# A change to a kernel

A Trainium2 kernel in raw Bass. Each change is traced through the code before it is run; then its result is given, and at the end why.

## The inputs

From the reference program:

~~~python
D_MODEL = 1024
BATCH = 1
SEQ = 512
DEPTH = 2
HEAD_DIM = 64
D_MIX = D_MODEL
DN_HEADS = 6
DN_WIDTH = DN_HEADS * HEAD_DIM
FX_HEADS = 6
FX_WIDTH = FX_HEADS * HEAD_DIM
POOL_GROUPS = 4
POOL_WIDTH = D_MIX - DN_WIDTH - FX_WIDTH
POOL_GROUP_DIM = POOL_WIDTH // POOL_GROUPS
POOL_WINDOWS = (2, 4, 8, 16)
CONV_WIDTH = 4
DN_CHUNK = 64
FX_BLOCK = 128
D_FF = 2816
N_EXPERTS = 8
TOP_K = 2
D_FF_EXPERT = 1536
N_DENSE = (DEPTH + 1) // 2
N_MOE = DEPTH // 2
EPS = 1e-6
N_IN = 4 * DN_WIDTH + 2 * DN_HEADS + 3 * FX_WIDTH + FX_HEADS + POOL_WIDTH
F32 = jnp.float32
DEPTH_2 = 1
CHUNK = 64
N_MEM = 256
A_HEADS = 8
A_HEAD_DIM = 64
A_WIDTH = A_HEADS * A_HEAD_DIM
DECAY_LORA = 64
AAA_LORA = 64
GATE_LORA = 128
LNX_EPS = 64e-5
B_BLOCKS = 8
B_WIDTH = 512
B_BLOCK_DIM = B_WIDTH // B_BLOCKS
B_CONV = 4
LRU_C = 8.0
X_HEADS = 4
X_HEAD_DIM = D_MODEL // X_HEADS
FFN_CONV = 3
NORM_EPS = 1e-6
RWKV_COLS = 3 * A_WIDTH + DECAY_LORA + AAA_LORA + GATE_LORA
_drawn_inputs = setup_inputs
def setup_inputs(seed=0):
    out = dict(first_inputs(seed))
    for name, value in second_inputs(seed + 1).items():
        if name != "x":
            out[name + "_2"] = value
    return out
def setup_inputs(seed=0):
    import zlib
    import numpy as np
    out = dict(_drawn_inputs(seed))
    spreads = {}
    factors = {'fx_qnorm': 3.849,
     'fx_knorm': 3.444,
     'b_in_2': 2.725,
     'k_k_2': 8.0,
     'k_a_2': 3.254,
     'lnx_g_2': 4.09,
     'lnx_b_2': 8.0,
     'conv_b_b_2': 3.892,
     'b_rg_a_2': 8.0,
     'b_rg_x_2': 8.0,
     'norm_x_g_2': 8.0,
     'norm_mem_g_2': 7.849,
     'ffn_conv_b_2': 33.618,
     'norm_ffn_g_2': 8.0}
    for name, (base, spread) in spreads.items():
        noise = np.random.default_rng([zlib.crc32(name.encode()), seed]).standard_normal(out[name].shape)
        drawn = base * np.exp(spread * noise) if base else spread * noise
        out[name] = __import__('jax').numpy.asarray(drawn.astype(out[name].dtype))
    for name, factor in factors.items():
        out[name] = (out[name] * factor).astype(out[name].dtype)
    return out
~~~

## The kernel

This version passes the check below. Parts that the changes do not touch are left out, as marked.

~~~python
import math
from contextlib import ExitStack
import concourse.bass as bass
from concourse import mybir
F32 = mybir.dt.float32
F32R = mybir.dt.float32r
ALU = mybir.AluOpType
ACT = mybir.ActivationFunctionType
AX = mybir.AxisListType
P = 128
T = 512
D = 1024
DT = D // P
TT = T // P
HD = 64
# ... lines 16 to 24 left out
        self.columns = {}
# ... lines 26 to 31 left out
def turn_identity(m, pe, out, n):
    for _ in range(n):
        pe.transpose(out, m.ident[:, :], m.ident[:, :])
# ... lines 35 to 38 left out
    def sb(self, name, shape, dt=F32):
        self.tensors += 1
        return self.enter_context(self.nc.sbuf_tensor(f"{self.what}_{self.tensors}_{name}", shape, dt))
    def banks(self):
        return self.m.all_banks
    def sem(self, name):
        s = self.m.free_sems.pop() if self.m.free_sems else self.nc.alloc_semaphore(f"{name}_{self.what}_{len(self.sems)}")
        self.sems.append(s)
        return s
# ... lines 48 to 55 left out
class Part:
    def __init__(self, sync=None, gpsimd=None, tensor=None, scalar=None, vector=None, start=None, first_tap=None, taps=None,
                 squares=None, sums=None, root=None, scaled=None, steps=None, opened=None):
        self.sync, self.gpsimd, self.tensor, self.scalar, self.vector = sync, gpsimd, tensor, scalar, vector
        self.start, self.first_tap, self.taps, self.squares, self.sums = start, first_tap, taps, squares, sums
        self.root, self.scaled, self.steps, self.opened = root, scaled, steps, opened
# ... lines 62 to 93 left out
    total = sum(len(names) * n for names, _, n, _, _ in params)
    stages = -(-total // P)
    m.early = Early(m, EARLY_AT)
    m.ident = persist.sb("ident", [P, P])
    m.ones = persist.sb("ones", [P, P])
# ... lines 99 to 111 left out
        ps = ph.banks()
        zeroed, filled, const, masked = ph.sem("zeroed"), ph.sem("filled"), ph.sem("const"), ph.sem("masked")
        x_landed = [ph.sem(f"x_landed{t}") for t in range(TT)]
        turned, copied_even, copied_odd = ph.sem("turned"), ph.sem("copied_even"), ph.sem("copied_odd")
        block = ph.enter_context(nc.Block())
        places, at = [], 0
# ... lines 118 to 182 left out
    def __init__(self, m, ph, ps, x, gain, hi, lo, n=T, full=None, rstd=None, keep=None):
# ... lines 184 to 255 left out
        self.tiles, self.hi, self.lo = tiles, hi, lo
# ... lines 257 to 293 left out
        self.rooted, self.scaled, self.rounded, self.done = (ph.sem(f"z_{n}") for n in ("rooted", "scaled", "rounded", "done"))
# ... lines 295 to 297 left out
        act.activation(self.logs, self.logs, ACT.Exp, scale=-0.5).then_inc(self.rooted, 1)
# ... lines 299 to 325 left out
        kt, width, at = sources[0].shape[1], sum(src.shape[2] for src in sources), 0
# ... lines 327 to 336 left out
        self.after, self.tiles_a_group = after, tiles_a_group
# ... lines 338 to 347 left out
        tiles = self.half(q)
# ... lines 349 to 355 left out
    pairs = groups // 2
# ... lines 357 to 376 left out
        ps = ph.banks()
        landed = [[ph.sem(f"landed{s}{q}") for q in range(2)] for s in range(2)]
        first = first and first(ph, ps[:, 7:8])
        rounded, split, full, taken = (ph.sem(s) for s in ("rounded", "split", "full", "taken"))
# ... lines 381 to 392 left out
        at = [[0, 0], [0, 0]]
# ... lines 394 to 401 left out
        def place(j, i, k):
            job = jobs[j]
            slot = (group0[j] + k) % 2
            return slot, i * 2 + (group0[j] + k), [
                i * (16 * job.loads[q]) + (land0[j][slot][q] + 16 * job.loads[q] * (k // 2 + 1)) for q in range(2)]
        def bank(j, k):
            return 4 * ((group0[j] + k) % 2)
# ... lines 409 to 450 left out
        def walk(eng, split_group, empty, before, then, at_first, after_second, extra, opened=None):
# ... lines 452 to 683 left out
    scaled, silu_done, h_done, h_rounded = (ph.sem(n) for n in ("scaled", "silu_done", "h_done", "h_rounded"))
# ... lines 685 to 713 left out
    gate, up, down = m.ins["ffn_gate"][0], m.ins["ffn_up"][0], m.ins["ffn_down"][0]
    half = 11
# ... lines 716 to 725 left out
    m.before = persist.sb("before", [P, CH])
# ... lines 727 to 736 left out
    for base, step, mult in ((0, 1, -HD), (HD - 1, -1, HD)):
# ... lines 738 to 745 left out
    def step(ins):
        nonlocal n
        n += 1
        ins.then_inc(done, 1)
        pool.wait_ge(done, n)
    def keep(view, base, pattern, mult, op=ALU.is_ge, fill=0.0):
        step(pool.affine_select(out=view, in_=view, compare_op=op, fill=fill, base=base, pattern=pattern,
                                channel_multiplier=mult))
# ... lines 754 to 756 left out
        for half in halves:
# ... lines 758 to 760 left out
    for half in halves:
# ... lines 762 to 768 left out
        for half in halves:
# ... lines 770 to 778 left out
    H, pairs = r.heads, r.heads // 2
# ... lines 780 to 784 left out
        ps = ph.banks()
# ... lines 786 to 973 left out
    pairs = r.heads // 2
# ... lines 975 to 978 left out
        ps = ph.banks()
# ... lines 980 to 1098 left out
def turn_part(m, ph, ps, pairs, n=T, banks=8):
    nt = n // P
    tiles = [(src, dst, tile) for src, dst, k in pairs for tile in range(k)]
    turned, kept = ph.sem("turned"), ph.sem("kept")
# ... lines 1103 to 1109 left out
    def vector(dve):
        for k, (_, dst, tile) in enumerate(tiles):
            dve.wait_ge(turned, k + 1)
            dve.tensor_copy(dst[:, :, tile * P:(tile + 1) * P],
                            ps[:, k % banks, 0:n].rearrange("p (t n) -> p t n", t=nt)).then_inc(kept, 1)
    return Part(tensor=tensor, vector=vector)
def turn_phase(m, pairs, n=T):
# ... lines 1117 to 1134 left out
    return Job(groups, nf, load, hi if hi is not None else m.act_hi, lo if lo is not None else m.act_lo, dve, n=more.get("n", T))
def add_job(m, w, ps, nf=2):
# ... lines 1137 to 1156 left out
        ps = ph.banks()
# ... lines 1158 to 1160 left out
        rounded, split, full, taken = (ph.sem(s) for s in ("rounded", "split", "full", "taken"))
# ... lines 1162 to 1167 left out
        N = len(halves)
        bank = lambda g: 4 * (g % 2)
        early_landed = m.early.sent
        landed_by, total = [], [0, 0, 0]
# ... lines 1172 to 1301 left out
    sq_q, sq_k, spare = three(s["a_flat"][:, :]), three(s["z_flat"][:, :]), three(s["bd_flat"][:, :])
# ... lines 1303 to 1308 left out
    row = [ph.sb(f"row{q}", [P, T]) for q in range(2)]
# ... lines 1310 to 1314 left out
    (tap, conv, silu, squared, summed, logged, rooted, normed) = (
        ph.sem(n) for n in ("tap", "conv", "silu", "squared", "summed", "logged", "rooted", "normed"))
    (fsquared, fsummed, flogged, frooted, fnormed) = (
        ph.sem(n) for n in ("fsquared", "fsummed", "flogged", "frooted", "fnormed"))
    g_act, g_dve, rows_done, spread, made, turned, kept = (
        ph.sem(n) for n in ("g_act", "g_dve", "rows_done", "spread", "made", "turned", "kept"))
# ... lines 1321 to 1323 left out
    consts, landed, pooled, p_full, p_kept = (ph.sem(n) for n in ("consts", "landed", "pooled", "p_full", "p_kept"))
# ... lines 1325 to 1377 left out
    def keep(act, n, dst, p, bank=7):
# ... lines 1379 to 1499 left out
    steps = [0]
    def step(dve, ins):
        steps[0] += 1
        ins.then_inc(pooled, 1)
        dve.wait_ge(pooled, steps[0])
    def means(dve, j):
        src, into, other = xp[:, j], spare[:, 0], spare[:, 1]
# ... lines 1507 to 1514 left out
        for rows, total in ((slice(0, HD), into), (slice(HD, P), src)):
# ... lines 1516 to 1594 left out
    def turn(pe, src, p, bank=7):
# ... lines 1596 to 1664 left out
    return Part(sync=sync, gpsimd=gpsimd, scalar=scalar, vector=vector, tensor=tensor, start=start)
def forget_attention_part(m, ph, ps, r, fx, masked):
    H, PIECES = 6, 6 * TT
    q, k, v, v_tok, o_t, q_even, k_even = fx.q, fx.k, fx.v, fx.v_tok, fx.o, fx.q_even, fx.k_even
    prob, prob_t = (m.nc.alloc_sbuf_tensor_at(m.name(n), [P, DT, T], F32, offset=at) for n, at in (("prob", m.hi_at), ("prob_t", m.lo_at)))
    top, total = ph.sb("top", [P, 2, TT]), ph.sb("total", [P, 2, TT])
    v_turned, v_kept, even_copied, even_own, odd_own, odd_keys = (
        ph.sem(s) for s in ("v_turned", "v_kept", "even_copied", "even_own", "odd_own", "odd_keys"))
    scored, causal, topped, exped, inverse, normed, turned, kept, out_full, out_kept = (
        ph.sem(s) for s in ("scored", "causal", "topped", "exped", "inverse", "normed", "turned", "kept", "out_full", "out_kept"))
# ... lines 1675 to 1752 left out
    def scalar(act, n):
        if n == -2:
            copy_even(act, 0)
        if n == -1:
            for p in range(3):
# ... lines 1758 to 1763 stand in the diff
            if h >= 2:
                act.wait_ge(turned, TT * (h - 1))
                act.wait_ge(normed, TT * (h - 1))
            w = (i + 1) * P
            act.activation(prob[:, TT * (h % 2) + i, 0:w], ps[:, 4 + n % 2, 0:w], ACT.Exp, bias=top[:, h % 2, i:i + 1],
                           accum_out=total[:, h % 2, i:i + 1]).then_inc(exped, 1)
# ... lines 1770 to 1778 left out
                copy_even(act, p)
# ... lines 1780 to 1791 stand in the diff
            last = ps[:, 4 + n % 2, i * P:(i + 1) * P]
            dve.tensor_tensor(last, last, m.causal[:, :], ALU.add).then_inc(causal, 1)
            dve.wait_ge(causal, n + 1)
            if n >= 2 * TT:
                dve.wait_ge(exped, n - 2 * TT + 1)
            dve.tensor_reduce(top[:, h % 2, i:i + 1], ps[:, 4 + n % 2, 0:(i + 1) * P], AX.X, ALU.max, negate=True).then_inc(topped, 1)
        if n > LAG + 2 and (n - LAG - 2) % (2 * TT) == 0:
            pair = (n - LAG - 2) // (2 * TT) - 1
            dve.wait_ge(out_full, pair + 1)
            dve.tensor_copy(o_t[:, pair, :], ps[:, 7, :]).then_inc(out_kept, 1)
    part = Part(gpsimd=gpsimd, tensor=tensor, scalar=scalar, vector=vector)
    part.STEPS = PIECES + LAG + 3
    part.exped, part.kept, part.out_kept, part.PIECES, part.PAIRS = exped, kept, out_kept, PIECES, H // 2
    return part
def dn_core_phase(m, layer, r, fx, ready, then):
    nc = m.nc
    pairs, L = 3, 6
    with Phase(m, "core") as ph:
# ... lines 1810 to 1812 left out
        own = lambda p, k: (x, xt)[k][0:HD, p].rearrange("p k t n -> p (k t n)")
        ps = ph.banks()
# ... lines 1815 to 1817 left out
        low, exped = ph.sem("low"), ph.sem("exped")
# ... lines 1819 to 1823 left out
        weighed, squared, summed, logged, rounded, split = (
# ... lines 1825 to 1869 left out
        def _(pe):
# ... lines 1871 to 1963 left out
            for c in range(NCH):
                t, o = c // 2, (c % 2) * CH
                if c == 0:
# ... lines 1967 to 1974 stand in the diff
                if c == NCH - 1:
                    break
                attention.tensor(pe, SCAN + 2 * c)
# ... lines 1978 to 1985 stand in the diff
                attention.tensor(pe, SCAN + 2 * c + 1)
# ... lines 1987 to 2180 left out
            r.last = s.sb("last", [P, 3, NCH])
# ... lines 2182 to 2211 left out
EXPERTS = 8
QUAD = P // 4
SLOTS = P + QUAD
ITEMS = (2 * T + EXPERTS * (SLOTS - 1)) // SLOTS
ITEM_COLS = 16
PICKED = 2 * P
ROUTE_AT = 181_248
class Route:
    EARLY = 6
    GAIN = "norm2_1"
    def __init__(self, m):
# ... lines 2223 to 2225 left out
        self.squared, self.added, self.weighted = (m.nc.alloc_semaphore(f"route_{n}") for n in ("squared", "added", "weighted"))
# ... lines 2227 to 2243 left out
        def vector(dve, j, group):
            if group >= 1:
                dve.wait_ge(job.taken, job.base + group)
                for k in (2 * group - 2, 2 * group - 1):
                    self.weigh(dve, k)
# ... lines 2249 to 2251 left out
        return Part(tensor=lambda pe, j, group, f: None, scalar=scalar, vector=vector, gpsimd=gpsimd)
def route_phase(m, route, x_tok, x_rows, place, lists, table, slots, spare, piece):
    nc = m.nc
    E, N = EXPERTS, ITEM_COLS
    assert ITEMS <= N
    with Phase(m, "route") as ph:
        h, acc = route.h, route.ring[:, 0, :]
        w = m.early.view(DT, E)
        w_landed = m.early.sent
        root_tok, length_tok, no_root = ph.sb("root_tok", [P, TT]), ph.sb("length_tok", [P, TT]), ph.sb("no_root", [P, 1])
        logits, prob, chosen = (ph.sb(n, [P, TT, E]) for n in ("logits", "prob", "chosen"))
        top = ph.sb("top", [P, TT])
        above, ties, lower = (ph.sb(n, [P, TT, E, E]) for n in ("above", "ties", "lower"))
        ints, more_ints = ph.sb("ints", [P, P], mybir.dt.int32), ph.sb("more_ints", [P, 4, QUAD], mybir.dt.int32)
        rows_i, first_i = ph.sb("rows_i", [P, N], mybir.dt.int32), ph.sb("first_i", [P, 1], mybir.dt.int32)
        own_i = ph.sb("own_i", [P, TT, N], mybir.dt.int32)
# ... lines 2268 to 2273 stand in the diff
        mine, shift, before = (ph.sb(n, [P, N]) for n in ("mine", "shift", "before"))
# ... lines 2275 to 2290 stand in the diff
        def _(pool):
            pool.iota(ints[:, :], [[1, P]], base=1, channel_multiplier=0).then_inc(consts, 1)
            pool.iota(more_ints[:, :, :], [[0, 4], [1, QUAD]], base=P + 1, channel_multiplier=0).then_inc(consts, 1)
            pool.iota(rows_i[:, :], [[1, N]], base=0, channel_multiplier=0).then_inc(consts, 1)
            pool.iota(first_i[:, :], [[0, 1]], base=0, channel_multiplier=1).then_inc(consts, 1)
            pool.iota(own_i[:, :, :], [[P, TT], [0, N]], base=0, channel_multiplier=1).then_inc(consts, 1)
# ... lines 2297 to 2305 left out
        def _(sp):
            for t in range(TT):
                sp.wait_ge(kept, 2 * t + 2)
                sp.dma_start(x_rows[t * P:(t + 1) * P, :], x_tok[:, t, :]).then_inc(stored, 16)
            sp.wait_ge(stored, 16 * TT)
        @block.scalar
        def _(act):
            for k in LATE:
                route.square(act, k)
# ... lines 2315 to 2320 stand in the diff
                    t, half = pieces[n]
                    act.wait_ge(turned, n + 1)
# ... lines 2323 to 2329 stand in the diff
            act.activation(chosen_t[0:E, :], ps[0:E, 7, :], ACT.Copy).then_inc(chosen_kept, 1)
            act.wait_ge(t_full, 3)
            act.wait_ge(filled, 5)
            act.activation(tall[PROB, :], ps[0:E, 1, :], ACT.Copy).then_inc(prob_kept, 1)
# ... lines 2334 to 2338 left out
        def _(pe):
            def turn(n):
# ... lines 2341 to 2343 left out
                for k in range(4):
                    last = pe.transpose(ps[:, 2 + n % RING, k * P:(k + 1) * P], h[:, 4 * half + k, t * P:(t + 1) * P], m.ident[:, :])
                last.then_inc(turned, 1)
            pe.wait_ge(m.early.landed, w_landed)
# ... lines 2348 to 2358 stand in the diff
            last.then_inc(summed, 1)
# ... lines 2360 to 2366 stand in the diff
                    last = pe.transpose(ps[0:E, b, t * P:(t + 1) * P], src[:, t, :], m.ident[:, :])
                last.then_inc(t_full, 1)
            pe.wait_ge(chosen_kept, 1)
            pe.matmul(ps[0:E, 7, :], m.upto[0:E, 0:E], chosen_t[0:E, :], start=True, stop=True).then_inc(nth_full, 1)
            pe.wait_ge(v_done, STEPS["tiles"])
# ... lines 2372 to 2377 stand in the diff
            for t in range(TT):
                last = pe.matmul(ps[:, 1, t * 3 * N:(t + 1) * 3 * N], tall[0:DEEP, t * P:(t + 1) * P],
                                 wide[0:DEEP, :, :].rearrange("p a n -> p (a n)"), start=True, stop=True)
            last.then_inc(made, 1)
            pe.matmul(ps[0:1, 7, 0:N], expert[0:E, :], wide[0:E, 0, :], start=True, stop=True)
            pe.matmul(ps[0:1, 7, N:N + 1], m.ones[0:E, 0:1], tiles[0:E, :], start=True, stop=True).then_inc(made, 1)
        @block.vector
        def _(dve):
            n = 0
            def step(ins):
                nonlocal n
                n += 1
                ins.then_inc(v_done, 1)
                dve.wait_ge(v_done, n)
            for k in LATE:
# ... lines 2393 to 2427 stand in the diff
            step(dve.tensor_reduce(chosen[:, :, :], above[:, :, :, :], AX.X, ALU.add))
            step(dve.tensor_scalar(chosen[:, :, :], chosen[:, :, :], 2.0, None, ALU.is_lt))
            dve.wait_ge(exped, 1)
            step(dve.tensor_tensor(prob[:, :, :], prob[:, :, :], chosen[:, :, :], ALU.mult))
            step(dve.tensor_reduce(top[:, :], prob[:, :, :], AX.X, ALU.add))
# ... lines 2433 to 2438 stand in the diff
            step(dve.tensor_reduce(tiles[0:E, :], more[0:E, :], AX.X, ALU.add))
# ... lines 2440 to 2445 stand in the diff
            step(dve.tensor_scalar(mine[0:E, :], item[0:E, :], end[0:E, :], None, ALU.is_lt))
            step(dve.tensor_scalar(before[0:E, :], item[0:E, :], begin[0:E, :], None, ALU.is_ge))
# ... lines 2448 to 2460 left out
def experts_phase(m, x_rows, y_rows, place, lists, table, slots, spare, piece, then):
    nc = m.nc
    PAIRS = 3
    A, B = 2 * PAIRS, 4
# ... lines 2465 to 2469 left out
        for half in group:
# ... lines 2471 to 2478 left out
    gate, up = (i_[n].rearrange("o e (k p) f -> p (o e) k f", p=P) for n in ("moe_gate", "moe_up"))
# ... lines 2480 to 2482 left out
    with Phase(m, "experts") as ph:
# ... lines 2484 to 2500 left out
        ps = ph.banks()
# ... lines 2502 to 2520 left out
        def _(sp):
            def load(i, v, e):
                c = v % U
                for q in range(2):
# ... lines 2525 to 2531 left out
                    else:
                        half, part = down_units[c - A]
# ... lines 2534 to 2723 left out
        def _(pe):
# ... lines 2725 to 2731 left out
            def turn_rows(n):
# ... lines 2733 to 2737 left out
                for d in range(DT):
                    last = pe.transpose(ps[:, 3, d * QUAD:(d + 1) * QUAD], xg_o[:, d * P:(d + 1) * P], m.ident[0:QUAD, 0:QUAD])
                last.then_inc(xg_turned, 1)
            pe.nop().then_inc(used, 2)
# ... lines 2742 to 2750 stand in the diff
                    pe.wait_ge(h_done, i * PAIRS + (j + 2))
                    pe.wait_ge(ht_done, i * PAIRS + (j + 1))
# ... lines 2753 to 2757 left out
                def rest_of_slots(v, x, first, begin, end):
                    kt = DT if v < A else 6
                    bank = 4 + (v % 2 if v < A else down_units[v - A][0])
# ... lines 2761 to 2768 left out
                def place_in(v):
                    if v < A:
                        return 0, True, True
                    part = down_units[v - A][1]
                    return 6 * part, part == 0, part == 1
                for v in range(U):
# ... lines 2775 to 2782 left out
                    else:
                        half, part = down_units[v - A]
# ... lines 2785 to 2827 left out
def moe_phase(m, route, then):
    x_rows = m.nc.dram_tensor("x_rows", [T, D], F32).ap()
    y_rows = m.nc.dram_tensor("y_rows", [3 * T, D], F32).ap()
    with Phase(m, "moe") as s:
        place, lists = s.sb("place", [P, TT, ITEM_COLS]), s.sb("lists", [P, TT, ITEM_COLS, 3])
        table, slots = s.sb("table", [1, ITEM_COLS + 1], mybir.dt.int32), s.sb("slots", [P, PICKED])
        spare, piece = s.sb("spare", [P, 2]), s.sb("piece", [P, 2])
# ... lines 2835 to 2838 left out
class SideTiles:
    def __init__(self, m, gain, rstd, weights, rows, at):
        place = lambda name, shape, offset: m.nc.alloc_sbuf_tensor_at(m.name(name), shape, F32, offset=offset)
# ... lines 2842 to 2847 left out
        self.landed, self.stored = ([m.nc.alloc_semaphore(f"{n}{q}") for q in range(2)] for n in ("side_landed", "side_stored"))
        self.weighted, self.full, self.kept, self.scaled = (
            m.nc.alloc_semaphore(n) for n in ("side_weighted", "side_full", "side_kept", "side_scaled"))
# ... lines 2851 to 2860 left out
    def tensor(self, pe, ps, n, steps=range(DT)):
# ... lines 2862 to 2879 left out
def rg_part(m, ph, ps, px, py, hi, lo, rg_w, gx, mult, lora_kept):
    i = m.ins
    N = 4
    wa, wx = rg_w
    xb, ga = (ph.sb(n, [P, N, T]) for n in ("xb", "ga"))
    lam, neg = ph.sb("lam", [P, N]), ph.sb("neg", [P, N])
    gelu, out, landed, conv, lam_a, lam_v, full, sig, v_done, a_done = (
        ph.sem(s) for s in ("gelu", "out", "landed", "conv", "lam_a", "lam_v", "full", "sig", "v_done", "a_done"))
# ... lines 2888 to 2891 left out
    bank = lambda n: n % 6
    def tensor(pe, n):
# ... lines 2894 to 2897 left out
        if n < 6:
            pe.wait_ge(lora_kept, n + 7)
# ... lines 2900 to 2908 stand in the diff
        act.wait_ge(lam_a, 1)
        act.activation(lam[:, :], lam[:, :], ACT.Exp, scale=-1.0).then_inc(lam_a, 1)
        act.wait_ge(lam_a, 2)
        act.activation(lam[:, :], lam[:, :], ACT.Ln, bias=m.ones[:, 0:1]).then_inc(lam_a, 1)
# ... lines 2913 to 2941 left out
    def start(dve):
        for j in range(N):
            dve.tensor_scalar(xb[:, j, :], px[:, j, :], col(m, "conv_b_w_3", j), col(m, "conv_b_b", j), ALU.mult,
                              ALU.add).then_inc(conv, 1)
            for s in range(1, 4):
# ... lines 2947 to 2952 stand in the diff
        dve.tensor_tensor(neg[:, :], lam[:, :], neg[:, :], ALU.subtract).then_inc(lam_v, 1)
# ... lines 2954 to 2961 left out
    def vector(dve):
        n = 1
        def step(ins):
            nonlocal n
            n += 1
            ins.then_inc(v_done, 1)
            dve.wait_ge(v_done, n)
        dve.wait_ge(v_done, 1)
        dve.wait_ge(a_done, 2 * N + 3)
        step(dve.tensor_tensor(mult[:, :, :], mult[:, :, :], px[:, :, :], ALU.mult))
        step(dve.memset(mult[:, :, 0:1], 1.0))
        step(dve.tensor_tensor(xb[:, :, :], xb[:, :, :], mult[:, :, :], ALU.mult))
        dve.wait_ge(gelu, 1)
        for j in range(N):
            step(dve.tensor_tensor_scan(px[:, j, :], ga[:, j, :], xb[:, j, :], 0.0, ALU.mult, ALU.add))
            step(dve.tensor_tensor(xb[:, j, :], px[:, j, :], py[:, j, :], ALU.mult))
        for j in range(N):
# ... lines 2979 to 2985 stand in the diff
    d = m.nc.alloc_sbuf_tensor_at(m.name("shift_d"), [P, 4, T], F32, offset=at)
# ... lines 2987 to 2989 left out
    def vector(dve, j, g):
        if (j, g) not in hooks:
            return
        n = hooks.index((j, g))
        tiles = parts[n]
        first, count = tiles[-1], len(tiles)
        if n == 0:
            dve.wait_ge(job.biased, N)
        else:
            dve.wait_ge(mixed, sum(len(t) for t in parts[:n]))
        x = rw[:, first:first + count]
        dve.tensor_tensor(d[:, 0:count, 1:T], x[:, :, 0:T - 1], x[:, :, 1:T], ALU.subtract).then_inc(diff, 1)
        dve.tensor_scalar(d[:, 0:count, 0:1], x[:, :, 0:1], -1.0, None, ALU.mult).then_inc(diff, 1)
        dve.wait_ge(diff, 2 * n + 2)
        for tile in tiles:
            dve.scalar_tensor_tensor(out=rw[:, tile, :], in0=d[:, tile - first, :], scalar=col(m, "mu_shift", tile), in1=rw[:, tile, :],
                                     op0=ALU.mult, op1=ALU.add).then_inc(mixed, 1)
# ... lines 3007 to 3011 left out
    return Part(tensor=lambda pe, j, g, f: None, scalar=scalar, vector=vector, gpsimd=lambda pool: None)
def rg_and_keys_phase(m, px, py, hi, lo, rw, side, lora, ld, a, g, rg_w, gx, mult, kk, b, bonus):
    with Phase(m, "rg") as ph:
        ps = ph.banks()
# ... lines 3016 to 3022 stand in the diff
            rg.sync(sp)
# ... lines 3024 to 3050 left out
        def _(act):
            up.scalar(act)
            rg.scalar(act, lambda act, n: side.keep(act, ps, n), keys)
            decays.scalar(act)
            side.keep(act, ps, 6)
# ... lines 3056 to 3063 stand in the diff
            keys.products(dve)
            rg.vector(dve)
            keys.bonus(dve)
class LoraWeights:
    def __init__(self, m, at):
# ... lines 3069 to 3071 left out
        self.landed = m.nc.alloc_semaphore("lora_landed")
    def load(self, sp):
        i = self.m.ins
        sp.dma_start(self.wa[0:HD, :], i["w_lora_up_2"][0]).then_inc(self.landed, 16)
        sp.dma_start(self.wa[HD:P, :], i["a_lora_up_2"][0]).then_inc(self.landed, 16)
# ... lines 3077 to 3087 stand in the diff
            lhs, rhs = ((wa[0:HD, cols], rw[0:HD, 12, :]), (wa[HD:P, cols], rw[HD:P, 12, :]), (wg[:, cols], rw[:, 13, :]))[q]
# ... lines 3089 to 3123 stand in the diff
    def __init__(self, m, ph, ps, rw, a, kk, b, bonus_rows):
        self.m, self.r, self.k, self.a, self.kk, self.b, self.rows = m, rw[:, 0:4], rw[:, 4:8], a, kk, b, bonus_rows
        self.one_less = ph.sb("one_less", [P, 4])
        self.sums = ps[:, self.BANK0:self.BANK0 + 4, :]
        self.done, self.rooted, self.summed = (ph.sem(n) for n in ("keys_done", "keys_rooted", "keys_summed"))
# ... lines 3129 to 3132 left out
    def step(self, dve, ins):
        self.n += 1
        ins.then_inc(self.done, 1)
        dve.wait_ge(self.done, self.n)
# ... lines 3137 to 3167 left out
        self.step(dve, dve.scalar_tensor_tensor(out=kk[:, :, :], in0=kk[:, :, :], scalar=-2.0 ** 15, in1=self.rows[:, :, :],
                                                op0=ALU.mult, op1=ALU.mult))
        self.step(dve, dve.scalar_tensor_tensor(out=self.b[:, :, :], in0=kk[:, :, :], scalar=-1.0, in1=self.a[:, :, :],
                                                op0=ALU.mult, op1=ALU.mult))
# ... lines 3172 to 3183 left out
def rw_scale_part(m, ph, rw, run, e, kk, b, bd, kd, last):
    N = 4
    r, k = rw[:, 0:4], rw[:, 4:8]
    v_done = ph.sem("v_done")
    chunks = lambda x: x.rearrange("p j (c t) -> p j c t", t=CH)
    def vector(dve):
        n = 0
        def step(ins):
            nonlocal n
            n += 1
            ins.then_inc(v_done, 1)
            dve.wait_ge(v_done, n)
        later = chunks(kk[:, :, :])[:, :, :, 1:CH].rearrange("p j c t -> p (j c) t")
        before = chunks(e[:, :, :])[:, :, :, 0:CH - 1].rearrange("p j c t -> p (j c) t")
        step(dve.tensor_tensor(later, later, before, ALU.mult))
        step(dve.tensor_copy(last[:, :, :], e[:, :, CH - 1:T:CH]))
        step(dve.tensor_tensor(b[:, :, :], b[:, :, :], run[:, :, :], ALU.mult))
        step(dve.tensor_tensor(k[:, :, :], k[:, :, :], run[:, :, :], ALU.mult))
        step(dve.tensor_tensor(r[:, :, :], r[:, :, :], e[:, :, :], ALU.mult))
        for j in range(N):
            end = last[:, j, :].unsqueeze(2).to_broadcast([P, NCH, CH])
            step(dve.tensor_tensor(chunks(bd[:, :, :])[:, j], chunks(b[:, :, :])[:, j], end, ALU.mult))
            step(dve.tensor_tensor(chunks(kd[:, :, :])[:, j], chunks(k[:, :, :])[:, j], end, ALU.mult))
    return Part(vector=vector, steps=v_done)
def rw_scale_and_turn_phase(m, rw, run, e, kk, b, bd, kd, v, r, side):
    N = 4
    with Phase(m, "rw_scale") as ph:
        ps = ph.banks()
        scale = rw_scale_part(m, ph, rw, run, e, kk, b, bd, kd, r.last)
        turned, kept = ph.sem("turned"), ph.sem("kept")
# ... lines 3214 to 3250 left out
ASIDE_BANKS = (2, 3, 6, 7)
# ... lines 3252 to 3325 left out
    def vector(dve, job, group):
        if (job, group) == (0, -1):
            for j in range(N):
                dve.wait_ge(summed, j + 1)
                dve.scalar_tensor_tensor(out=y[:, j, :], in0=bank(j), scalar=-1.0 / HD, in1=y[:, j, :], op0=ALU.mult,
                                         op1=ALU.add).then_inc(centred, 1)
        if (job, group) == (0, 1):
            for j in range(N):
                dve.wait_ge(rooted, j + 1)
                dve.scalar_tensor_tensor(out=y[:, j, :], in0=y[:, j, :], scalar=col(m, "lnx_g", j), in1=sq[:, j, :],
                                         op0=ALU.mult, op1=ALU.mult).then_inc(normed, 1)
            for j in range(N):
                dve.wait_ge(weighed, j + 1)
                dve.wait_ge(normed, j + 1)
                dve.scalar_tensor_tensor(out=y[:, j, :], in0=y[:, j, :], scalar=col(m, "lnx_b", j), in1=v[:, j, :],
                                         op0=ALU.add, op1=ALU.add).then_inc(shifted, 1)
            for j in range(N):
                dve.wait_ge(shifted, j + 1)
                dve.tensor_tensor(y[:, j, :], y[:, j, :], g[:, j, :], ALU.mult).then_inc(gated, 1)
        if (job, group) == (0, 2):
            for j in range(N):
                dve.wait_ge(rounded, j + 1)
                dve.tensor_tensor(lo[:, j, :], y[:, j, :], hi[:, j, :].bitcast(F32), ALU.subtract).then_inc(lo_done, 1)
        if (job, group) == (3, 2):
            for k in range(DT):
                dve.wait_ge(mem_rounded, 2 * (k // 2) + 2)
                dve.scalar_tensor_tensor(out=mem_lo[:, k, :], in0=mem_bank(k), scalar=col(m, "norm_mem_g", k),
                                         in1=mem_hi[:, k, :].bitcast(F32), op0=ALU.mult, op1=ALU.subtract).then_inc(mem_done, 1)
# ... lines 3354 to 3512 left out
def cross_attention_phase(m, q, k, v_tok, o_t, then):
    nc = m.nc
    H, M = 4, 256
# ... lines 3516 to 3621 left out
def cross_mixer(m, q, k, mem_hi, mem_lo, o_at):
    i = m.ins
    M = 256
# ... lines 3625 to 3640 left out
def conv_ffn_phase(m, last):
# ... lines 3642 to 3644 left out
    def all_jobs(ph, ps, norm):
        buffers, conv, wide, result = swiglu_buffers(ph, half), ph.sb("conv", [P, T]), ph.sb("wide", [P, T]), []
        for s in range(2):
# ... lines 3648 to 3660 left out
            def gate_of(eng, g, b, n, gated=gated, tap=tap, param=param):
                eng.tensor_tensor(wide[:, :], ps[:, b, :], norm.rstd[:, :], ALU.mult).then_inc(gated, 1)
                eng.wait_ge(tap[0], n)
                for d in (1, 2):
                    if d == 2:
                        eng.wait_ge(tap[1], n * 2 - 1)
                    ins = eng.scalar_tensor_tensor(out=conv[:, d:T], in0=wide[:, 0:T - d], scalar=param(f"ffn_conv_w_{2 - d}", g),
# ... lines 3668 to 3675 left out
class LastNorm:
    def __init__(self, m, gain):
# ... lines 3678 to 3680 left out
        self.squared, self.weighted, self.added = (m.nc.alloc_semaphore(f"last_{n}") for n in ("squared", "weighted", "added"))
# ... lines 3682 to 3790 left out
~~~

## The check

Each version is built for the chip and then run in the instruction-level simulator with its race detector on. The run must end, and the outputs must be finite and agree with the reference within bounds. A version can fail by a data race, a semaphore race, a deadlock, NaN or inf, wrong values, a read of memory that it has not written, or a refusal by the build. The simulator fills memory that was never written with NaN and refuses most reads of bytes that still belong to an earlier tile. The race detector takes semaphore waits and drains, with what follows from them, as order. Queue order serves between TensorE's matmuls and transposes, except in the row-tile case below; on another engine it does not order a compute instruction's write after an earlier compute instruction's read, whatever the distance. It also counts as data races, when nothing orders them, two engines on one PSUM bank and 32-partition quadrant, reads included; two matmuls from different row tiles of one tiling mode into one bank and quadrant; and two Pool instructions in which different Q7 cores both read or both write the same 16 partitions, the cores being counted from each operand's start partition. A wait on an engine's compute instruction covers its earlier compute instructions. Most reads of SBUF or PSUM bytes last written under another tensor's name are refused, padding included.

## Change 1, to the kernel above

~~~diff
--- before.py
+++ after.py
@@ -1758,6 +1758,11 @@
                 act.wait_ge(v_turned, p + 1)
                 act.activation(v_tok[:, :, p * P:(p + 1) * P], ps[:, 4 + p % 2, :].rearrange("p (t n) -> p t n", t=TT),
                                ACT.Copy).then_inc(v_kept, 1)
+        if 0 <= n - 1 < PIECES:
+            h, i = (n - 1) // TT, (n - 1) % TT
+            row = prob[:, TT * (h % 2) + i, 0:(i + 1) * P]
+            act.wait_ge(inverse, n)
+            act.activation(row, row, ACT.Copy, scale=total[:, h % 2, i:i + 1]).then_inc(normed, 1)
         if 0 <= n < PIECES:
             h, i = n // TT, n % TT
             act.wait_ge(topped, n + 1)
@@ -1780,12 +1785,8 @@
     def vector(dve, n):
         if 0 <= n - 1 < PIECES:
             h, i = (n - 1) // TT, (n - 1) % TT
-            w = (i + 1) * P
             dve.wait_ge(exped, n)
             dve.reciprocal(total[:, h % 2, i:i + 1], total[:, h % 2, i:i + 1]).then_inc(inverse, 1)
-            dve.wait_ge(inverse, n)
-            row = prob[:, TT * (h % 2) + i, 0:w]
-            dve.tensor_scalar(row, row, total[:, h % 2, i:i + 1], None, ALU.mult).then_inc(normed, 1)
         if 0 <= n < PIECES:
             h, i = n // TT, n % TT
             dve.wait_ge(scored, n + 1)
@@ -1967,8 +1968,8 @@
                     pe.wait_ge(w_kept, pairs)
                 if c:
                     pe.wait_ge(s_new, c + 1)
-                    for k in range(2):
-                        for p in range(pairs):
+                    for p in range(pairs):
+                        for k in range(2):
                             last = pe.matmul(ps[o:o + CH, k, p * HD:(p + 1) * HD], r.w_t[rows(k), p, c * CH:(c + 1) * CH],
                                              r.states[rows(k), c, p, :], start=True, stop=True)
                     last.then_inc(u_full, 1)
@@ -1978,8 +1979,8 @@
                 pe.wait_ge(u_new, c + 1)
                 if c == 0:
                     pe.wait_ge(tz_kept, pairs)
-                for k in range(2):
-                    for p in range(pairs):
+                for p in range(pairs):
+                    for k in range(2):
                         last = pe.matmul(ps[rows(k), 2 + c % 2, p * HD:(p + 1) * HD], r.bd_tok[o:o + CH, t, cols(p, k)],
                                          r.u_tok[o:o + CH, t, cols(p, k)], start=p == 0, stop=p == pairs - 1, skip_group_check=True)
                 last.then_inc(s_full, 1)
@@ -2268,6 +2269,7 @@
         item, expert = ph.sb("item", [P, N]), ph.sb("expert", [P, 1])
         chosen_t, run = ph.sb("chosen_t", [P, T]), ph.sb("run", [P, T])
         tall, wide = ph.sb("tall", [P, T]), ph.sb("wide", [P, 3, N])
+        by_expert = ph.sb("by_expert", [P, P])
         LIMITS = -(-T // SLOTS)
         tiles, begin, end = (ph.sb(n, [P, 1]) for n in ("tiles", "begin", "end"))
         limits, more = (ph.sb(n, [P, LIMITS]) for n in ("limits", "more"))
@@ -2275,16 +2277,18 @@
         RUN, PROB, NTH, ONE = (slice(32 * q, 32 * q + E) for q in range(4))
         DEEP = 3 * 32 + E
         ps = ph.banks()
-        consts, filled, summed, root, logits_full, centred, exped, turned, kept, stored = (
-            ph.sem(n) for n in ("consts", "filled", "summed", "root", "logits_full", "centred", "exped", "turned", "kept", "stored"))
+        consts, filled, summed, root, full, by_expert_done, logits_full, centred, exped, turned, kept, stored = (
+            ph.sem(n) for n in ("consts", "filled", "summed", "root", "full", "by_expert_done", "logits_full", "centred", "exped", "turned",
+                                "kept", "stored"))
         v_done, t_full, chosen_kept, prob_kept, nth_full, nth_kept, ended, made = (
             ph.sem(n) for n in ("v_done", "t_full", "chosen_kept", "prob_kept", "nth_full", "nth_kept", "ended", "made"))
         block = ph.enter_context(nc.Block())
         pieces = [(t, half) for t in range(TT) for half in range(2)]
         RING = 5
+        TURNS = (16, 8)
         LATE = range(route.EARLY, DT)
         STEPS, n = {}, 0
-        for name, steps in (("root", 12 + 2), ("prob", 2 + 4 + 4), ("tiles", 3), ("wide", 10)):
+        for name, steps in (("root", 9), ("prob", 8), ("tiles", 9), ("wide", 13)):
             n += steps
             STEPS[name] = n
         @block.gpsimd
@@ -2315,6 +2319,7 @@
             act.activation(no_root[:, :], m.ones[:, 0:1], ACT.Sqrt)
             act.wait_ge(summed, 1)
             act.activation(length_tok[:, :], ps[:, 0, 0:TT], ACT.Sqrt, scale=1.0 / D, bias=m.eps[:, 0:1]).then_inc(root, 1)
+            act.activation(no_root[:, :], m.ones[:, 0:1], ACT.Exp)
             act.wait_ge(v_done, STEPS["root"])
             def keep(some):
                 for n in some:
@@ -2323,7 +2328,7 @@
                     act.activation(x_tok[:, t, half * BANK:(half + 1) * BANK], ps[:, 2 + n % RING, :], ACT.Copy,
                                    scale=root_tok[:, t:t + 1]).then_inc(kept, 1)
             keep(range(0, 1))
-            act.wait_ge(centred, 3)
+            act.wait_ge(centred, 1)
             act.activation(prob[:, :, :], prob[:, :, :], ACT.Exp).then_inc(exped, 1)
             keep(range(1, 4))
             act.wait_ge(t_full, 2)
@@ -2348,11 +2353,16 @@
             for k in range(DT):
                 pe.wait_ge(route.weighted, k + 1)
                 for t in range(TT):
-                    last = pe.matmul(ps[:, 7, t * E:(t + 1) * E], h[:, k, t * P:(t + 1) * P], w[:, k, :], start=k == 0 and t == 0,
-                                     stop=k == DT - 1 and t == TT - 1, skip_group_check=True)
-            last.then_inc(logits_full, 1)
+                    last = pe.matmul(ps[t * QUAD:t * QUAD + E, 7, 0:P], w[:, k, :], h[:, k, t * P:(t + 1) * P], start=k == 0,
+                                     stop=k == DT - 1, skip_group_check=True)
+            last.then_inc(full, 1)
             for n in range(2):
                 turn(n)
+            pe.wait_ge(by_expert_done, 1)
+            for t in range(TT):
+                of_tile = slice(t * QUAD, t * QUAD + E)
+                last = pe.transpose(ps[:, 7, t * E:(t + 1) * E], by_expert[of_tile, :], m.ident[of_tile, of_tile])
+            last.then_inc(logits_full, 1)
             pe.wait_ge(route.added, DT - 1)
             for t in range(TT):
                 last = pe.matmul(ps[:, 0, t:t + 1], acc[:, t * P:(t + 1) * P], m.ones[:, 0:1], start=True, stop=True)
@@ -2360,7 +2370,7 @@
             for n in range(2, 5):
                 turn(n)
             pe.wait_ge(root, 1)
-            turn_identity(m, pe, ps[:, 1, 0:P], 6)
+            turn_identity(m, pe, ps[:, 1, 0:P], TURNS[0])
             pe.wait_ge(v_done, STEPS["prob"])
             for b, src in ((0, chosen), (7, chosen), (1, prob)):
                 for t in range(TT):
@@ -2372,6 +2382,7 @@
             pe.matmul(ps[0:E, 0, 0:1], m.upto[0:E, 0:E], tiles[0:E, :], start=True, stop=True).then_inc(ended, 1)
             for n in range(5, 8):
                 turn(n)
+            turn_identity(m, pe, ps[:, 2, 0:P], TURNS[1])
             pe.wait_ge(prob_kept, 1)
             pe.wait_ge(nth_kept, 1)
             pe.wait_ge(v_done, STEPS["wide"])
@@ -2393,35 +2404,25 @@
                 route.weigh(dve, k)
             for k in LATE:
                 route.add(dve, k)
+            dve.wait_ge(full, 1)
+            dve.tensor_copy(by_expert[:, :], ps[:, 7, 0:P]).then_inc(by_expert_done, 1)
             dve.wait_ge(consts, 5)
-            step(dve.tensor_copy(spare[:, 0:1], first_i[:, :]))
-            step(dve.tensor_scalar(spare[:, 1:2], spare[:, 0:1], float(P), None, ALU.add))
-            step(dve.tensor_scalar(piece[:, 0:1], spare[:, 0:1], float(QUAD), None, ALU.is_ge))
-            for q in (2, 3):
-                step(dve.scalar_tensor_tensor(out=piece[:, 0:1], in0=spare[:, 0:1], scalar=float(q * QUAD), in1=piece[:, 0:1],
-                                              op0=ALU.is_ge, op1=ALU.add))
-            step(dve.tensor_scalar(piece[:, 1:2], piece[:, 0:1], 4.0, None, ALU.add))
-            step(dve.tensor_copy(lists[:, :, :, 0], own_i[:, :, :]))
-            step(dve.tensor_copy(slots[:, 0:P], ints[:, :]))
-            step(dve.tensor_copy(slots[:, P:PICKED].rearrange("p (c n) -> p c n", c=4), more_ints[:, :, :]))
             step(dve.tensor_copy(item[:, :], rows_i[:, :]))
             step(dve.tensor_copy(expert[:, :], first_i[:, :]))
             step(dve.tensor_scalar(limits[:, :], item[:, 0:LIMITS], float(SLOTS), None, ALU.mult))
+            spread = lambda ap: ap.unsqueeze(2).to_broadcast([P, TT, E])
+            own = logits[:, :, :].unsqueeze(3).to_broadcast([P, TT, E, E])
+            other = logits[:, :, :].unsqueeze(2).to_broadcast([P, TT, E, E])
             dve.wait_ge(logits_full, 1)
             step(dve.tensor_copy(logits[:, :, :], ps[:, 7, 0:TT * E].rearrange("p (t e) -> p t e", t=TT)))
+            step(dve.tensor_reduce(top[:, :], logits[:, :, :], AX.X, ALU.max))
+            step(dve.tensor_tensor(prob[:, :, :], logits[:, :, :], spread(top[:, :]), ALU.subtract))
+            step(dve.tensor_tensor(above[:, :, :, :], other, own, ALU.is_gt))
+            step(dve.tensor_tensor(ties[:, :, :, :], other, own, ALU.is_equal))
             dve.wait_ge(root, 1)
             step(dve.reciprocal(root_tok[:, :], length_tok[:, :]))
             assert n == STEPS["root"]
-            spread = lambda ap: ap.unsqueeze(2).to_broadcast([P, TT, E])
-            dve.tensor_reduce(top[:, :], logits[:, :, :], AX.X, ALU.max).then_inc(centred, 1)
-            dve.wait_ge(centred, 1)
-            dve.tensor_tensor(prob[:, :, :], logits[:, :, :], spread(top[:, :]), ALU.subtract).then_inc(centred, 1)
-            dve.wait_ge(centred, 2)
             dve.tensor_tensor(prob[:, :, :], prob[:, :, :], spread(root_tok[:, :]), ALU.mult).then_inc(centred, 1)
-            own = logits[:, :, :].unsqueeze(3).to_broadcast([P, TT, E, E])
-            other = logits[:, :, :].unsqueeze(2).to_broadcast([P, TT, E, E])
-            step(dve.tensor_tensor(above[:, :, :, :], other, own, ALU.is_gt))
-            step(dve.tensor_tensor(ties[:, :, :, :], other, own, ALU.is_equal))
             dve.wait_ge(filled, 5)
             step(dve.tensor_tensor(ties[:, :, :, :], ties[:, :, :, :], lower[:, :, :, :], ALU.mult))
             step(dve.tensor_tensor(above[:, :, :, :], above[:, :, :, :], ties[:, :, :, :], ALU.add))
@@ -2433,6 +2434,13 @@
             step(dve.reciprocal(top[:, :], top[:, :]))
             step(dve.tensor_tensor(prob[:, :, :], prob[:, :, :], spread(top[:, :]), ALU.mult))
             assert n == STEPS["prob"]
+            step(dve.tensor_copy(spare[:, 0:1], first_i[:, :]))
+            step(dve.tensor_scalar(spare[:, 1:2], spare[:, 0:1], float(P), None, ALU.add))
+            step(dve.tensor_scalar(piece[:, 0:1], spare[:, 0:1], float(QUAD), None, ALU.is_ge))
+            for q in (2, 3):
+                step(dve.scalar_tensor_tensor(out=piece[:, 0:1], in0=spare[:, 0:1], scalar=float(q * QUAD), in1=piece[:, 0:1],
+                                              op0=ALU.is_ge, op1=ALU.add))
+            step(dve.tensor_scalar(piece[:, 1:2], piece[:, 0:1], 4.0, None, ALU.add))
             dve.wait_ge(t_full, 1)
             step(dve.tensor_tensor_scan(run[0:E, :], m.ones[0:E, 0:1].to_broadcast([E, T]), ps[0:E, 0, :], 0.0, ALU.mult, ALU.add))
             step(dve.tensor_scalar(more[0:E, :], limits[0:E, :], run[0:E, T - 1:T], None, ALU.is_lt))
@@ -2440,6 +2448,9 @@
             assert n == STEPS["tiles"]
             dve.wait_ge(chosen_kept, 1)
             step(dve.tensor_tensor(tall[RUN, :], run[0:E, :], chosen_t[0:E, :], ALU.mult))
+            step(dve.tensor_copy(lists[:, :, :, 0], own_i[:, :, :]))
+            step(dve.tensor_copy(slots[:, 0:P], ints[:, :]))
+            step(dve.tensor_copy(slots[:, P:PICKED].rearrange("p (c n) -> p c n", c=4), more_ints[:, :, :]))
             dve.wait_ge(ended, 1)
             step(dve.tensor_copy(end[0:E, :], ps[0:E, 0, 0:1]))
             step(dve.tensor_tensor(begin[0:E, :], end[0:E, :], tiles[0:E, :], ALU.subtract))
@@ -2742,9 +2753,9 @@
             pe.nop().then_inc(raw_used, HALVES)
             pe.nop().then_inc(h_turned, 1)
             pe.nop().then_inc(silu_done, 1)
-            turn_identity(m, pe, ps[:, 7, 0:P], 10)
+            turn_identity(m, pe, ps[:, 7, 0:P], 6)
             list_slots(0)
-            turn_identity(m, pe, ps[:, 7, 0:P], 52)
+            turn_identity(m, pe, ps[:, 7, 0:P], 56)
             turn_rows(0)
             with pe.Fori(0, items(pe)) as i:
                 def turn(j):
@@ -2900,9 +2911,8 @@
         else:
             pe.wait_ge(sig, n - 5)
         w = wx if n >= N else wa
-        pe.matmul(ps[0:HD, bank(n), :], w[0:HD, j, :], xb[0:HD, j, :], start=True, stop=True).then_inc(full, 1)
-        pe.wait_ge(full, 2 * n + 1)
-        pe.matmul(ps[HD:P, bank(n), :], w[HD:P, j, :], xb[HD:P, j, :], start=True, stop=True).then_inc(full, 1)
+        for half in (slice(0, HD), slice(HD, P)):
+            pe.matmul(ps[half, bank(n), :], w[half, j, :], xb[half, j, :], start=True, stop=True).then_inc(full, 1)
     def scalar(act, keep, keys):
         act.activation(py[:, :, :], py[:, :, :], ACT.Gelu_apprx_tanh).then_inc(gelu, 1)
         act.activation(lam[:, :], lam_cols, ACT.Abs).then_inc(lam_a, 1)
@@ -2947,6 +2957,7 @@
                 dve.wait_ge(conv, 4 * j + s)
                 dve.scalar_tensor_tensor(out=xb[:, j, s:T], in0=px[:, j, 0:T - s], scalar=col(m, f"conv_b_w_{3 - s}", j),
                                          in1=xb[:, j, s:T], op0=ALU.mult, op1=ALU.add).then_inc(conv, 1)
+    def lambdas(dve):
         dve.tensor_scalar(neg[:, :], lam_cols, 0.0, None, ALU.min).then_inc(lam_v, 1)
         dve.wait_ge(lam_v, 1)
         dve.wait_ge(lam_a, 3)
@@ -2979,7 +2990,7 @@
             dve.wait_ge(out, j + 1)
             step(dve.tensor_tensor(lo[:, j, :], xb[:, j, :], hi[:, j, :].bitcast(F32), ALU.subtract))
     part = Part(sync=sync, tensor=tensor, scalar=scalar, start=start, vector=vector, scaled=gated, steps=sig)
-    part.v_done = v_done
+    part.v_done, part.lambdas = v_done, lambdas
     return part
 def shift_beside(m, ph, rw, job, at):
     N = 14
@@ -3016,7 +3027,7 @@
         up = lora_part(m, ph, ps, rw, ld, a, g, lora)
         rg = rg_part(m, ph, ps, px, py, hi, lo, rg_w, gx, mult, up.steps)
         keys = KeysPart(m, ph, ps, rw, a, kk, b, bonus)
-        decays = decays_part(m, ph, ld, gx, mult, up.scaled, rg.v_done)
+        decays = decays_part(m, ph, ld, gx, mult, up.steps, rg.v_done)
         block = ph.enter_context(m.nc.Block())
         @block.sync
         def _(sp):
@@ -3056,8 +3067,8 @@
         @block.vector
         def _(dve):
             rg.start(dve)
-            up.vector(dve)
             keys.squares(dve, up.steps)
+            rg.lambdas(dve)
             keys.lengths(dve)
             rg.scaled(dve)
             decays.vector(dve)
@@ -3077,11 +3088,13 @@
         sp.dma_start(self.wg[:, :], i["g_lora_up_2"][0]).then_inc(self.landed, 16)
 def lora_part(m, ph, ps, rw, ld, a, g, lora):
     wa, wg = lora.wa, lora.wg
-    full, kept, scaled = (ph.sem(s) for s in ("lora_full", "lora_kept", "lora_scaled"))
+    full, kept = (ph.sem(s) for s in ("lora_full", "lora_kept"))
+    def place(n):
+        return (n % 2, n // 2) if n < 8 else (2, n - 8)
     def tensor(pe):
         pe.wait_ge(lora.landed, 48)
         for n in range(12):
-            q, j = n // 4, n % 4
+            q, j = place(n)
             cols = slice(j * P, (j + 1) * P)
             if n >= 6:
                 pe.wait_ge(kept, n - 5)
@@ -3089,35 +3102,29 @@
             pe.matmul(ps[:, n % 6, :], lhs, rhs, start=True, stop=True).then_inc(full, 1)
     def scalar(act):
         for n in range(12):
-            q, j = n // 4, n % 4
+            q, j = place(n)
             act.wait_ge(full, n + 1)
             if q == 2:
                 act.activation(g[:, j, :], ps[:, n % 6, :], ACT.Copy).then_inc(kept, 1)
             else:
                 dst, name = ((ld, "w0"), (a, "a0"))[q]
                 act.activation(dst[:, j, :], ps[:, n % 6, :], ACT.Sigmoid, bias=col(m, name, j)).then_inc(kept, 1)
-    def vector(dve):
-        for j in range(4):
-            dve.wait_ge(kept, j + 1)
-            dve.tensor_scalar(ld[:, j, :], ld[:, j, :], -math.exp(-0.5), None, ALU.mult).then_inc(scaled, 1)
-    part = Part(tensor=tensor, scalar=scalar, vector=vector, steps=kept)
-    part.scaled = scaled
-    return part
-def decays_part(m, ph, ld, run, e, ld_scaled, rg_steps):
-    N = 4
+    return Part(tensor=tensor, scalar=scalar, steps=kept)
+def decays_part(m, ph, ld, run, e, lora_kept, rg_steps):
+    N, RATE = 4, math.exp(-0.5)
     GATED, MULT_READ = 1, 4
     scanned, raised = ph.sem("decays_scanned"), ph.sem("decays_raised")
     def vector(dve):
-        dve.wait_ge(ld_scaled, N)
+        dve.wait_ge(lora_kept, 8)
         dve.wait_ge(rg_steps, GATED)
         for j in range(N):
             dve.tensor_tensor_scan(run[:, j, :], m.reset[:, :], ld[:, j, :], 0.0, ALU.mult, ALU.add).then_inc(scanned, 1)
     def scalar(act):
         act.wait_ge(scanned, N)
         act.wait_ge(rg_steps, MULT_READ)
-        act.activation(e[:, :, :], run[:, :, :], ACT.Exp).then_inc(raised, 1)
+        act.activation(e[:, :, :], run[:, :, :], ACT.Exp, scale=-RATE).then_inc(raised, 1)
         act.wait_ge(raised, 1)
-        act.activation(run[:, :, :], run[:, :, :], ACT.Exp, scale=-1.0).then_inc(raised, 1)
+        act.activation(run[:, :, :], run[:, :, :], ACT.Exp, scale=RATE).then_inc(raised, 1)
     return Part(scalar=scalar, vector=vector)
 class KeysPart:
     BANK0 = 2
~~~

### Trace

1. Hunks in order.
- Forget attention: the multiply of `prob` rows by `total` moves from `vector` to `scalar`; `inverse`, `normed`.
- Core scan: two matmul nests swap `p` and `k`; banks 0, 1 and 2 + c%2.
- Route buffers: new `by_expert` [128,128], semaphores `full` and `by_expert_done`, `TURNS`, new `STEPS`.
- Route ACT: a dummy `Exp` on `no_root`; `centred` threshold 3 becomes 1.
- Route PE: logits go to `ps[t*QUAD:t*QUAD+E, 7, 0:P]`, then four transposes into bank 7; 16 identity turns in bank 1; 8 new ones in bank 2.
- Route DVE: copy to `by_expert`, steps reordered.
- Experts: identity turns 10/52 become 6/56 in bank 7.
- rg: a wait between two half matmuls goes; `lambdas` splits off `start`.
- Lora/decays: order of `n` changes, the scaling of `ld` moves into `Exp` scales.

2. Attention. Trip n=1: ACT waits `inverse` 1; DVE raised it after `dve.wait_ge(exped, 1)`, so the row and `total` written by ACT's exp are complete. ACT scales `prob[:,0,0:128]` and raises `normed` to 1. It then waits `topped` 2, which DVE raises after `inverse` 1 in the same call. Middle trip n=8 (h=2): exp waits `normed` 4 and `turned` 4, covering head 0's row and `total`. Last, n=24: `inverse` 24 follows DVE's wait for `exped` 24. All `normed` increments now come from one engine. Copy with a per-partition scale is a form ACT already uses for `x_tok`. Closed.

3. Core scan. Are different row tiles put in one bank? In the first nest `rows(k)` chooses the row tile and `k` the bank, so each bank sees one. In the second nest all six matmuls take rows `o:o+CH`; outputs `rows(k)` fall in separate quadrants. For each k, p=0 carries `start` and p=1, 2 follow without it, so the written-bits are cleared once per quadrant pair, as the Trainium skill's PSUM page describes for groups sharing a bank. The last matmul is still p=2, k=1, so the increments cover the rest. Closed.

4. Route step counts. Root: item, expert, limits, logits copy, max, subtract, `above`, `ties`, reciprocal = 9. Prob: ties×lower, above+ties, reduce, is_lt, ×chosen, sum, reciprocal, ×top = 8. Tiles: two `spare`, four `piece`, scan, more, tiles = 9. Wide: the former 10 plus three copies = 13. The asserts hold. `centred` is raised once, after `prob` is fully scaled, and ACT waits for 1. Closed.

5. `by_expert` copy reads 128 partitions of bank 7 although only 8 per quadrant are written by the new matmuls. Is the remainder unwritten? `banks()` returns one `m.all_banks`, and the earlier attention filled `ps[:, 7, :]` through that tensor. The copy gets stale finite values there, and the transposes read only `by_expert[of_tile, :]`, rows t*32 to t*32+7. For each t the logits matmul has its own quadrant, with `start=k == 0`, accumulating k=0..7. DVE waits `full`, PE waits `by_expert_done`. Closed.

6. The four transposes: `pe.transpose(ps[:, 7, t*E:(t+1)*E], by_expert[of_tile, :], m.ident[of_tile, of_tile])`. The operands start at partitions 0, 32, 64 and 96 with K=8, so each sits in a different row tile of one mode. Each output spans all 128 partitions of bank 7: columns 0–7, 8–15, 16–23, 24–31. Does anything order them? The loop contains no wait; the sole increment is on the last. Disjoint columns do not help: the Trainium skill's PSUM page reports that two TensorE writes from different row tiles into one bank and quadrant collide, raising the error at four or more fp32 columns, and here there are eight. Queue order is not accepted by the check across row tiles of one mode in one bank and quadrant. This is a race on every schedule.

7. The new `turn_identity(m, pe, ps[:, 2, 0:P], TURNS[1])`. It follows `for n in range(5, 8): turn(n)`. With `RING = 5`, turn(5) writes bank 2 + 5%5 = 2, turn(6) bank 3, turn(7) bank 4. ACT reads piece 5 by `ps[:, 2 + n % RING, :]` after `turned` 6 and raises `kept` to 6. Is there a wait for `kept` 6 ahead of the identity turns? None is printed between them; the head of `turn` is left out, and reuse of its own bank needs only `kept` 3 for turn(7). So the printed lines let PE overwrite columns 0–127 of piece 5 with the identity while ACT is yet to read, or is reading, that bank. This is a second race, and a possible wrong `x_tok`. The 16 turns in bank 1 precede the `prob` transposes into the same bank on one queue and are never read; those close.

8. Experts: the sum of identity turns stays 62 in bank 7, with `list_slots(0)` still between; no new access.

9. rg halves. n=0 writes `ps[0:64, 0]` from rows 0–63 and `ps[64:128, 0]` from rows 64–127. The row tiles differ, but the output quadrants are 0–1 against 2–3, so bank-and-quadrant sharing does not arise. Increments remain two per n. `lambdas` still waits `lam_a` 3 and now runs after `keys.squares`; ACT's `up.scalar` precedes `rg.scalar`, so `kept` does not depend on DVE.

10. Lora and decays. `place` gives n=0..7 alternating `ld` and `a`, j=0..3, then `g`. `kept` 8 therefore covers all `ld` and `a`. The scan over unscaled sigmoid values is linear with zero seed, and `Exp` with `scale=-RATE` and `RATE` restores the factor. The removed `up.vector` took `scaled` with it, whose printed waiter now waits `kept` 8. rg's wait `lora_kept` n+7 covers bank n's last reader, lora n+6. Closed; the thresholds inside `keys.squares` are left out.

11. Ranking. The transposes of step 6 come first in the route phase and are unordered on every schedule; the bank 2 overwrite of step 7 comes later and is the same class. Legality of a PE tile at partition 96 in the builder is not settled by the printed code, a smaller risk of a refusal. The forecast is a data race in the route phase, on bank 7 or else bank 2.

Verdict before the run: it fails with a data race (chance of passing: 6 in 100).

### Result

The version failed with a data race.

~~~text
PsumBankConflict: PSUM bank conflict (core 0): PE WRITE(psum) and the earlier PE WRITE(psum) both use PSUM bank 7, partitions 0-31, and nothing orders them: the earlier instruction is PE instruction #5989 and engine PE is only synchronized with PE instructions through #5980. PSUM collision: two Tensor Engine matmuls from different row tiles (stationary operands at SBUF partitions 0 and 32, tiling mode 32x128) write the same PSUM bank quadrant (partitions 0-127 and 0-127) without ordering. The PE array runs different row tiles of one tiling mode concurrently; on trn2 this is NRT error 1004 (PSUM_COLLISION) at 4 or more fp32 columns per matmul and silently wrong sums at 1-2 columns.
Prior Instruction I-10487 :  PE Matmult wait:S[added_proj_6_6]>=1 out=[dt.float32@psum_set+3584:[[4096, 128], [1, 8]]] in=[dt.float32@keep_1_1_ident_set:[[128, 8], [1, 8]], dt.float32@route_22_22_by_expert_set:[[128, 8], [1, 128]]] start_tensor_calc=True stop_tensor_calc=True is_transpose=True tile_size=(32, 128) tile_position=(0, 0) 
Current Instruction I-10488 :  PE Matmult out=[dt.float32@psum_set+3592:[[4096, 128], [1, 8]]] in=[dt.float32@keep_1_1_ident_set+4128:[[128, 8], [1, 8]], dt.float32@route_22_22_by_expert_set+4096:[[128, 8], [1, 128]]] start_tensor_calc=True stop_tensor_calc=True is_transpose=True tile_size=(32, 128) tile_position=(32, 0) 
~~~

## Trying a fix

Step 6 found it: I-10487 and I-10488 are the `t` 0 and 1 transposes of `by_expert`, row tiles 0 and 32, bank 7. Each needs the previous one's completion. Step 7's bank 2 turns, and the dummy `Exp` rewriting `no_root` without a wait, are also mended.

~~~diff
--- before.py
+++ after.py
@@ -2320,4 +2320,5 @@
             act.wait_ge(summed, 1)
             act.activation(length_tok[:, :], ps[:, 0, 0:TT], ACT.Sqrt, scale=1.0 / D, bias=m.eps[:, 0:1]).then_inc(root, 1)
+            act.wait_ge(root, 1)
             act.activation(no_root[:, :], m.ones[:, 0:1], ACT.Exp)
             act.wait_ge(v_done, STEPS["root"])
@@ -2362,6 +2363,7 @@
             for t in range(TT):
                 of_tile = slice(t * QUAD, t * QUAD + E)
-                last = pe.transpose(ps[:, 7, t * E:(t + 1) * E], by_expert[of_tile, :], m.ident[of_tile, of_tile])
-            last.then_inc(logits_full, 1)
+                if t:
+                    pe.wait_ge(logits_full, t)
+                pe.transpose(ps[:, 7, t * E:(t + 1) * E], by_expert[of_tile, :], m.ident[of_tile, of_tile]).then_inc(logits_full, 1)
             pe.wait_ge(route.added, DT - 1)
             for t in range(TT):
@@ -2383,5 +2385,5 @@
             for n in range(5, 8):
                 turn(n)
-            turn_identity(m, pe, ps[:, 2, 0:P], TURNS[1])
+            turn_identity(m, pe, ps[:, 5, 0:P], TURNS[1])
             pe.wait_ge(prob_kept, 1)
             pe.wait_ge(nth_kept, 1)
@@ -2414,5 +2416,5 @@
             own = logits[:, :, :].unsqueeze(3).to_broadcast([P, TT, E, E])
             other = logits[:, :, :].unsqueeze(2).to_broadcast([P, TT, E, E])
-            dve.wait_ge(logits_full, 1)
+            dve.wait_ge(logits_full, TT)
             step(dve.tensor_copy(logits[:, :, :], ps[:, 7, 0:TT * E].rearrange("p (t e) -> p t e", t=TT)))
             step(dve.tensor_reduce(top[:, :], logits[:, :, :], AX.X, ALU.max))
~~~

Each transpose now follows the previous one's increment, and DVE waits for all four. Bank 5 last held piece 3; ACT reads it before raising `chosen_kept`, for which PE has already waited. The wait for `root` is on ACT's own earlier instruction and cannot deadlock. The remaining risk is a later fault that the first stop hid, in the route's tail or in the rg phase, whose lines are partly left out. Chance of passing: 77 in 100.

The patched version passed the check.

The run confirms that a wait between the four transposes, with `dve.wait_ge(logits_full, TT)`, removes the collision in the simulator; the patched version was not run on a chip. This cures the fault and gives up the overlap of the four row tiles. Neither the move to bank 5 nor the wait before the dummy `Exp` was run alone, so neither is proven necessary. One transpose of the whole of `by_expert`, with the copy to `logits` reading `E` columns from each `t * QUAD`, would be another mend; it was not run.

## Why change 1 failed

The deciding rule, in the message and in the Trainium skill's PSUM page, is that queue order does not separate different row tiles of one tiling mode in one bank and quadrant; disjoint columns do not help. Before the change the logits matmuls took `h[:, k, t * P:(t + 1) * P]`, all 128 partitions, so they shared one row tile and queue order served.

A chip would be harmed: the message gives error 1004 at four or more fp32 columns per matmul, and each transpose writes eight.

The trace in hindsight. The forecast was right, and step 6 decided it. Step 7's second fault, identity turns over bank 2 before `kept` 6, rested on the left-out head of `turn` and was not run alone. The patched version avoids it: the turns go to bank 5 after PE's wait for `chosen_kept`, which ACT raises after `keep(range(1, 4))`, so piece 3 has been read. Step 11's doubt about a tile at partition 96 is settled for the build, since the patched version keeps that slice. No step examined the two ACT writes of `no_root`, between which the patched version puts a wait; whether they would fail without it is not run. Step 10 left the `keys.squares` thresholds open; the simulator pass settles them there.

To carry over. When a change gives TensorE matmuls or transposes different row tiles of one tiling mode, keep their outputs out of one PSUM bank and quadrant or order them by a wait or an explicit drain, because disjoint columns and queue order do not separate them. The two halves of step 9 may share a bank, since their output quadrants differ. Then recheck every later user of any bank newly taken.
